# A change to a kernel

A Trainium2 kernel in raw Bass for eight cores. Each change is traced through the code before it is run; then its result is given, and at the end why.

## The inputs

From the reference program:

~~~python
D_MODEL = 1024
BATCH = 1
SEQ = 512
DEPTH = 1
FOX_HEADS = 16
FOX_HEAD_DIM = 64
FOX_WIDTH = FOX_HEADS * FOX_HEAD_DIM
Q_BLOCK = 128
FORGET_BIAS_CENTER = 3.0
GLA_HEADS = 4
GLA_KEY_DIM = D_MODEL // 2
GLA_VAL_DIM = D_MODEL
GLA_HK = GLA_KEY_DIM // GLA_HEADS
GLA_HV = GLA_VAL_DIM // GLA_HEADS
GLA_GATE_RANK = 16
GLA_GATE_NORMALIZER = 16.0
GLA_CHUNK = 64
SPLIT_SIZES = (FOX_WIDTH, FOX_WIDTH, FOX_WIDTH, FOX_HEADS,
               GLA_KEY_DIM, GLA_KEY_DIM, GLA_VAL_DIM, GLA_GATE_RANK, GLA_VAL_DIM,
               D_MODEL, D_MODEL)
IN_COLS = int(sum(SPLIT_SIZES))
SPLIT_POINTS = tuple(int(p) for p in np.cumsum(SPLIT_SIZES)[:-1])
PEER_HEADS = 8
PEER_NKEYS = 128
PEER_N_EXPERTS = PEER_NKEYS * PEER_NKEYS
PEER_QDIM = 256
PEER_HALF = PEER_QDIM // 2
PEER_TOPK = 16
PEER_TOKEN_CHUNK = 128
ALPHA = (2.0 * DEPTH) ** 0.25
BETA = (8.0 * DEPTH) ** -0.25
LN_EPS = 1e-5
RMS_EPS = 1e-6
kernel_name = 'fox_gla_peer_deepnorm_hybrid'
def setup_inputs(seed: int = 0) -> dict:
    key = jax.random.key(seed)
    ks = jax.random.split(key, 20)
    D = D_MODEL
    def nrm(k, shape, scale):
        return jax.random.normal(k, shape, jnp.float32) * scale
    x = nrm(ks[0], (BATCH, SEQ, D), 1.0)
    col_scale = (1.0, 1.0, BETA, 1.0, 1.0, 1.0, BETA, 1.0, 1.0, 1.0, 1.0)
    col_vec = jnp.concatenate([jnp.full((n,), s, jnp.float32) for n, s in zip(SPLIT_SIZES, col_scale)])
    w_in = nrm(ks[1], (DEPTH, D, IN_COLS), D ** -0.5) * col_vec
    b_fgate = FORGET_BIAS_CENTER + nrm(ks[2], (DEPTH, FOX_HEADS), 0.5)
    w_gla_g2 = nrm(ks[3], (DEPTH, GLA_GATE_RANK, GLA_KEY_DIM), GLA_GATE_RANK ** -0.5)
    b_gla_g2 = nrm(ks[4], (DEPTH, GLA_KEY_DIM), 0.1)
    gla_norm_g = 1.0 + nrm(ks[5], (DEPTH, GLA_HV), 0.05)
    w_br_fox = nrm(ks[6], (DEPTH, FOX_WIDTH, D), FOX_WIDTH ** -0.5 * BETA)
    w_br_gla = nrm(ks[7], (DEPTH, GLA_VAL_DIM, D), GLA_VAL_DIM ** -0.5 * BETA)
    w_o = nrm(ks[8], (DEPTH, D, D), D ** -0.5 * BETA)
    ln1_g = 1.0 + nrm(ks[9], (DEPTH, D), 0.05)
    ln1_b = nrm(ks[10], (DEPTH, D), 0.02)
    peer_wq = nrm(ks[11], (DEPTH, D, PEER_HEADS * PEER_QDIM), D ** -0.5)
    peer_subkeys = nrm(ks[12], (DEPTH, PEER_HEADS, 2, PEER_NKEYS, PEER_HALF), PEER_HALF ** -0.5)
    peer_u = nrm(ks[13], (DEPTH, PEER_N_EXPERTS, D), D ** -0.5)
    peer_v = nrm(ks[14], (DEPTH, PEER_N_EXPERTS, D), BETA)
    ln2_g = 1.0 + nrm(ks[15], (DEPTH, D), 0.05)
    ln2_b = nrm(ks[16], (DEPTH, D), 0.02)
    return {'x': x, 'w_in': w_in, 'b_fgate': b_fgate, 'w_gla_g2': w_gla_g2, 'b_gla_g2': b_gla_g2,
            'gla_norm_g': gla_norm_g, 'w_br_fox': w_br_fox, 'w_br_gla': w_br_gla, 'w_o': w_o,
            'ln1_g': ln1_g, 'ln1_b': ln1_b, 'peer_wq': peer_wq, 'peer_subkeys': peer_subkeys,
            'peer_u': peer_u, 'peer_v': peer_v, 'ln2_g': ln2_g, 'ln2_b': ln2_b}
def setup_inputs(seed=0):
    import zlib
    import numpy as np
    out = dict(_drawn_inputs(seed))
    spreads = {}
    factors = {'b_gla_g2': 3.095, 'gla_norm_g': 2.897, 'ln2_b': 2.86}
    for name, (base, spread) in spreads.items():
        noise = np.random.default_rng([zlib.crc32(name.encode()), seed]).standard_normal(out[name].shape)
        drawn = base * np.exp(spread * noise) if base else spread * noise
        out[name] = __import__('jax').numpy.asarray(drawn.astype(out[name].dtype))
    for name, factor in factors.items():
        out[name] = (out[name] * factor).astype(out[name].dtype)
    return out
~~~

## The kernel

This version passes the check below. Parts that the changes do not touch are left out, as marked.

~~~python
from contextlib import ExitStack
import concourse.bass as bass
from concourse import mybir
F32 = mybir.dt.float32
F32R = mybir.dt.float32r
BF16 = mybir.dt.bfloat16
U32 = mybir.dt.uint32
ALU = mybir.AluOpType
ACT = mybir.ActivationFunctionType
AX_X = mybir.AxisListType.X
CORES = 8
P = 128
D = 1024
T = 512
OWN = T // CORES
PAST = T - OWN
TB = T // P
KD = D // P
HALF = 512
COLS = 256
PIECE = KD // 2 * COLS
FOX_HEADS, FOX_DIM = 16, 64
PAIRS = FOX_HEADS // 2
GLA_HEADS, GLA_DK, GLA_DV = 4, 128, 256
SUB = 32
SUBS = OWN // SUB
GATE_NORM = 16.0
RANK = 16
PEER_HEADS, NKEYS, TOPK = 8, 128, 16
HEAD_GROUPS = PEER_HEADS // 2
PICKS = HEAD_GROUPS * TOPK
ALPHA = 2.0 ** 0.25
LN_EPS = 1e-5
RMS_EPS = 1e-6
MASKED = -1e30
LARGEST = 3.0e38
DECAY_CAP = 1e17
KB = 1024
ORDER = [(chunk[:-1], int(chunk[-1])) for chunk in """
    gk0 gq1 fq1 gq0 gk1 fq0 fq2 fk0 fq3 fv0 gog0 gog1 gog2 fk1 gog3 gv0 gv1 fv1 gv2 zg0 gv3 zg1 fk2 zg2 zg3 fk3 bg3
    fv2 bg2 zf0 zf1 bg0 fv3 bg1 zf3 zf2 bf0 bf1 bf2 bf3 wo0 wo1 wo2 wo3 wq0 wq1 wq2 wq3 wq4 wq5 wq6 wq7""".split()]
BY_KEY, BY_ROW, WHOLE = ("gk", "fk"), ("fv",), "wq"
AT = {chunk: n for n, chunk in enumerate(ORDER)}
BY_HALVES = ("bf", "wo")
def pieces():
    order = []
    for name, i in ORDER:
        if name not in BY_HALVES:
            order += [(name, i, 0), (name, i, 1)]
        elif i == 0:
            order += [(name, chunk, half) for half in range(2) for chunk in range(D // COLS)]
    return order
PIECE_ORDER = pieces()
PIECES = len(PIECE_ORDER)
SPLIT_PIECES = 2 * AT[WHOLE, 0]
BEHIND = {
# ... lines 57 to 65 left out
GLA_TURN_BEFORE = 6
EXTRAS = [[(step[:-1], int(step[-1])) for step in BEHIND.get(name + str(i), "").split()] for name, i in ORDER]
def unit_of(name, i, blk=0):
    return (name, 2 * i + blk) if name in BY_KEY + BY_ROW else (name, i if name in ("wo", "wq") else i // 2)
def units():
    begun, first, last = {}, {}, {}
    for n, (name, i, half) in enumerate(PIECE_ORDER):
        for blk in range(2):
            unit = unit_of(name, i, blk)
            begun.setdefault(unit, len(begun))
            first.setdefault(unit, n)
            last[unit] = n
    return begun, first, last
UNIT, FIRST_PIECE, LAST_PIECE = units()
DONE_ORDER = sorted(UNIT, key=lambda unit: (LAST_PIECE[unit], unit[1]))
FOLD_KINDS = ("gog", "zf", "zg", "gv")
GATE_KINDS = ("bf", "bg")
ENDING = [[unit for unit in DONE_ORDER if LAST_PIECE[unit] // 2 == n] for n in range(len(ORDER))]
RING = 4
RAW, MORE_RAW = 6, 4
SPLIT, MORE_SPLIT = 4, 2
RAWS, SPLITS = RAW + MORE_RAW, SPLIT + MORE_SPLIT
GV_END = 2 * AT["gv", 3] + 2
def behind_step(step):
    return 2 * next(n for n, steps in enumerate(EXTRAS) if (step, 0) in steps) + 2
def places(last, count, more):
    held = {s: None for s in range(count)}
    place, before = [], []
    for n in range(last):
        held.update({count + s: GV_END - 1 for s, since in enumerate(more) if since == n})
        s = min(held, key=lambda s: (-1 if held[s] is None else held[s], s))
        place.append(s)
        before.append(held[s])
        held[s] = n
    return place, before
PLACE, BEFORE = places(SPLIT_PIECES + RAWS, RAW,
                       [behind_step("gla_norm") + SPLITS] * 2 + [behind_step("gla_turn") + SPLITS] * 2)
PLACE += range(RAWS, RAWS + PIECES - len(PLACE))
BEFORE += [SPLIT_PIECES - 1] * (PIECES - len(BEFORE))
RAW_KB = [128 + 4 * s for s in range(RAW)] + [192, 104, 84, 88] + [152 + 4 * s for s in range(2 * SPLIT)]
PART, PART_BEFORE = places(SPLIT_PIECES, SPLIT, [GV_END + SPLIT - 1] * MORE_SPLIT)
LEAD = {
    "gq0": 5, "gk1": 0, "fq2": 3, "fk0": 5, "gog0": 5, "gog1": 0, "gog2": 2, "gog3": 6, "gv1": 1, "gv2": 6, "zg0": 5,
    "zg1": 1, "fk2": 5, "zg2": 5, "zg3": 5, "fk3": 6, "bg3": 1, "fv2": 1, "bg2": 6, "zf0": 5, "zf1": 0, "bg0": 6,
    "fv3": 6, "zf3": 6, "zf2": 6, "bf0": 2, "bf2": 3, "bf3": 2, "wo0": 0, "wo1": 2, "wo2": 2, "wo3": 2,
}
SPLIT_AT, done = [], 0
for n, (name, i) in enumerate(ORDER):
    upto = max(done, min(2 * n + 2 + LEAD.get(name + str(i), SPLIT), SPLIT_PIECES))
    SPLIT_AT.append(range(done, upto))
    done = upto
GATHERS = [(group, k) for group in range(HEAD_GROUPS) for k in range(TOPK)]
TILES, TILES_KB, TILE_KB = 14, 64, 8
BATCHES = [(group, first, first + 4) for group in range(HEAD_GROUPS) for first in range(0, TOPK, 4)]
BATCHES[-1:] = [(HEAD_GROUPS - 1, TOPK - 4, TOPK - 2), (HEAD_GROUPS - 1, TOPK - 2, TOPK - 1), (HEAD_GROUPS - 1, TOPK - 1, TOPK)]
MOST = 4
ROUTED_FIRST = 2
ROUTE_BEFORE = {1: 2, 3: 3}
START_WARMING, WARMING = 4, 3
X1_BANK = (7, 5)
WO_BANK = (6, 7, 4, 5)
class Steps:
    def __init__(self, eng, sem):
        self.eng, self.sem, self.total = eng, sem, 0
    def did(self, instruction):
        instruction.then_inc(self.sem, 1)
        self.total += 1
        return self.total
    def then(self, instruction):
        self.did(instruction)
        self.eng.wait_ge(self.sem, self.total)
def decoder_layer(nc, xT, x_rows, x_own, key_bias, w_pieces, w_small, b_fgate, w_g2, b_g2, gla_g, ln1_cols, subkeys,
                  uv_tab, ln2_g, ln2_b, out):
    c8 = nc.dram_tensor("c8_scratch", (FOX_HEADS, T), F32).ap()
    with ExitStack() as ctx:
        ctx.enter_context(nc.allow_non_contiguous_dma(reason="small parameter loads"))
        def sem(name):
            return ctx.enter_context(nc.semaphore(name))
        origin = (nc.sbuf_base + 31) // 32 * 32
        def at(name, shape, dt, kb):
            size = 2 if dt == BF16 else 4
            for n in shape[1:]:
                size *= n
            start = origin + int(kb * KB)
            assert start + size <= 229344, (name, start + size)
            return nc.alloc_sbuf_tensor_at(name, shape, dt, offset=start)
        XRAW = at("xT_raw", [P, KD, T], F32, 0)
        FK = at("fox_kT", [P, PAIRS, T], F32, 0)
        RRAW = at("x_rows_raw", [P, TB, D], F32, 16)
        FV = at("fox_v", [P, TB, D], F32, 16)
        XH = at("xT_hi", [P, KD, T], F32R, 32)
        XL = at("xT_lo", [P, KD, T], F32R, 48)
        RH = at("x_rows_hi", [P, TB, D], F32R, 64)
        RL = at("x_rows_lo", [P, TB, D], F32R, 80)
        pr = [at(f"probs{b}", [P, T], F32, 64 + 2 * b) for b in range(2)]
        PT = [at(f"probsT{b}", [P, TB, P], F32, 68 + 2 * b) for b in range(2)]
        FS = at("foxT_parts", [P, PAIRS, P], F32R, 72)
        ZF = at("fox_gate", [P, D], F32, 76)
        ZG = at("gla_gate", [P, D], F32, 80)
        OG = at("out_gate", [OWN, D], F32, 84)
        GO = at("gla_rows", [OWN, D], F32, 88)
        BR = at("fox_rows_gated", [P, D], F32, 92)
        GK = at("gla_kT", [P, GLA_HEADS, T], F32, 96)
        BS = at("decay_sum", [P, GLA_HEADS, T], F32, 104)
        MG = at("gla_rows_gated", [P, D], F32, 96)
        WR = at("w_o_rows", [P, D], F32, 100)
        gn_row = at("gla_norm_rows", [OWN, GLA_DV], F32, 92)
        squares = at("gla_squares", [OWN, D], F32, 104)
        GS = at("glaT_parts", [P, KD, P], F32R, 108)
# ... lines 175 to 177 left out
        AXS = at("gla_tokens_parts", [P, GLA_HEADS, KD, P], F32R, 112)
        raw = [at(f"piece_raw{s}", [P, PIECE], F32, RAW_KB[s]) for s in range(RAWS)]
        hi = [at(f"piece_hi{s}", [P, PIECE], F32R, 152 + 4 * s if s < SPLIT else 112 + 4 * (s - SPLIT))
              for s in range(SPLITS)]
        lo = [at(f"piece_lo{s}", [P, PIECE], F32R, 168 + 4 * s if s < SPLIT else 120 + 4 * (s - SPLIT))
              for s in range(SPLITS)]
        XS = at("x_own_parts", [P, KD, P], F32R, 184)
        BQ = at("fox_q_blocks", [P, PAIRS, P], F32, 188)
        QR = at("q_rows", [P, D], F32, 192)
        GQR = at("gla_q_rows", [P, HALF], F32, 192)
# ... lines 188 to 197 left out
        ATH = at("gla_scores_hi", [P, TB, COLS], F32R, 96)
        ATL = at("gla_scores_lo", [P, TB, COLS], F32R, 100)
        cb = [at(f"c_rows{b}", [P, T], F32, 196 + 2 * b) for b in range(2)]
        ones = at("ones", [P, T], F32, 196)
        QT = at("q_tilde", [P, GLA_HEADS, OWN], F32, 200)
        QI = at("q_inter", [P, GLA_HEADS, OWN], F32, 201)
        KO = at("k_own", [P, SUBS, GLA_HEADS, OWN], F32, 202)
        fold_tmp = [at(f"fold_lo{b}", [OWN, HALF], F32, 200 + 2 * b) for b in range(2)]
        ident = at("ident", [P, P], F32, 204)
        FF = at("fold", [P, P], F32, 204.5)
        fold_bf = at("fold_bf", [OWN, P], BF16, 205)
        mask_bf = at("mask_bf", [OWN, OWN], BF16, 205.25)
        maskT = at("maskT", [P, OWN], F32, 205.375)
        iota = at("iota", [P, TOPK], F32, 205.625)
        bf_col = at("b_fgate_col", [FOX_HEADS, 1], F32, 205.6875)
        bg_col = at("b_g2_col", [P, GLA_HEADS], F32, 205.71875)
# ... lines 214 to 224 left out
        MS = at("mergedT_parts", [P, KD, P], F32R, 32)
        XN = at("x_own_rows", [P, D], F32, 36)
# ... lines 227 to 232 left out
        XA = at("x1_scaled", [P, HALF], F32, 36)
        Y = at("y", [P, HALF], F32, 38)
        stats2 = at("ln2_stats", [P, 2, 6], F32, 56)
        sk = at("subkeysT", [P, 2 * PEER_HEADS, NKEYS], F32, 0)
        PQ = [at(f"peer_q_rows{b}", [P, HALF], F32, 8 + 2 * b) for b in range(2)]
        qT = [at(f"peer_qT{b}", [P, 2, 2, OWN], F32, 12 + b) for b in range(2)]
        left = at("scores_left", [P, 2, NKEYS], F32, 14)
        cand = at("candidates", [P, TOPK, TOPK], F32, 15)
        cand8 = at("candidates_of_8", [P, 8, 8], F32, 22)
        cleft = at("candidates_left", [P, TOPK * TOPK], F32, 16)
        pick = [at(f"pick{p}", [P, TOPK, TOPK], F32, 17 + p) for p in range(2)]
        top_v = at("top_values", [P, 2, TOPK], F32, 19)
        top_i = at("top_places", [P, 2, TOPK], U32, 19.125)
        top_f = at("top_places_f", [P, 2, TOPK], F32, 19.25)
        best = at("best_values", [P, HEAD_GROUPS, TOPK], F32, 19.375)
        pos = at("best_places", [P, TOPK], U32, 19.625)
        pos_ab = at("best_ab", [P, 2, TOPK], U32, 19.6875)
        pos_f = at("best_ab_f", [P, 2, TOPK], F32, 19.8125)
        exp_ij = at("expert_ij", [P, 2, TOPK], F32, 19.9375)
        expert = at("expert", [P, PICKS], U32, 20.125)
        gate = at("gate", [P, HEAD_GROUPS, TOPK], F32, 20.375)
        gsum = at("gate_sum", [P, HEAD_GROUPS], F32, 20.625)
        dots = at("u_dots", [P, HEAD_GROUPS, TOPK], F32, 20.75)
        coef = at("coefficients", [P, HEAD_GROUPS, TOPK], F32, 21)
        sel = [at(f"select{b}", [P, MOST, OWN], F32, 24 + b) for b in range(2)]
        u_junk = [at(f"u_products{b}", [P, D], F32, (60, 32)[b]) for b in range(2)]
        tiles = [at(f"gathered{s}", [P, 2 * D], F32, TILES_KB + TILE_KB * s) for s in range(TILES)]
        PS = [ctx.enter_context(nc.psum_tensor(f"bank{b}", [P, HALF], F32)) for b in range(8)]
        names = """
            consts_made params_loaded kbias_loaded rows_loaded xh_made xl_made rh_made rl_made xs_made act_step
            dve_step misc_hi misc_lo misc_full misc_copied misc_folded pre_full gg_made ff_ln_made ff_min_made c8_made
            c8_stored g_abs_made g_ln_made g_min_made decay_made hi_made lo_dve lo_pool piece_used past_decay own_diff
            own_exp copied past_keys own_ready gq_full gq_read at_full at0_made ath_made atl_made ax_full axh_made
            axl_made fq_full bq_made s_full sneg_made exp_done p_normed t_full pt_made pv_full foxh_made foxl_made
            fv_made fold_lo fold_done sq_made ssq_var ssq_std gla_normed gates_ready gla_gated gt_full gsh_made
            gsl_made m_made mt_full msh_made msl_made wo_full h1_made z_made late_loaded x1r_full var_made std_made
            x1_made x1t_full sk_loaded qt_full qt_made sc_full sc_read best_made gate_exp idx_made gate_made gelu_made
            sel_made u_used v_used half_stats stats_shared xa_made gn_loaded ln2_loaded ln2_full ln2_made var2_made
            std2_made y_made y_stored x1t_act x1t_dve""".split()
        S = {name: sem(name) for name in names}
        x_loaded = [sem(f"x_loaded{part}") for part in range(4)]
        raw_loaded = [sem(f"raw_loaded{s}") for s in range(max(PLACE) + 1)]
        cb_loaded = [sem(f"cb_loaded{b}") for b in range(2)]
        tile_loaded = [sem(f"tile_loaded{s}") for s in range(TILES)]
        FOLD = {unit: n for n, unit in enumerate(u for u in DONE_ORDER if u[0] in FOLD_KINDS)}
        COPIED = {unit: n for n, unit in enumerate(u for u in DONE_ORDER if u[0] not in FOLD_KINDS + GATE_KINDS + BY_ROW)}
        GATED = {unit: n for n, unit in enumerate(u for u in DONE_ORDER if u[0] in GATE_KINDS)}
        piece_places = raw + wq_more
        def loaded(eng, n):
            earlier = [m for m in range(n) if PLACE[m] == PLACE[n]]
            eng.wait_ge(raw_loaded[PLACE[n]], 16 * (len(earlier) + 1))
        def gathered(eng, n):
            eng.wait_ge(tile_loaded[n % TILES], 16 * (n // TILES + 1))
        def wait_unit(eng, unit):
            eng.wait_ge(S["piece_used"], LAST_PIECE[unit] + 1)
            return PS[UNIT[unit] % RING]
        def wait_read(eng, unit):
            name, i = unit
            if name in FOLD_KINDS:
                eng.wait_ge(S["fold_done"], FOLD[unit] + 1)
            elif name in GATE_KINDS:
                eng.wait_ge(S["m_made"], GATED[unit] + 1)
            elif name in BY_ROW:
                eng.wait_ge(S["fv_made"], i + 1)
            else:
                eng.wait_ge(S["copied"], COPIED[unit] + 1)
        block = ctx.enter_context(nc.Block())
        @block.sync
        def _(sp):
            def after(n):
                if n == 2 * AT["gk", 1] + 1:
                    sp.dma_start(RRAW[:, :, :], x_rows.rearrange("(b p) d -> p b d", p=P)).then_inc(S["rows_loaded"], 16)
                if n == 2 * AT["bf", 3] + 1:
                    sp.wait_ge(S["piece_used"], 2 * AT["fv", 3] + 2)
                    for dst, src in ((XN[0:OWN, :], x_own), (XN[OWN:P, :], x_own), (ln_cols[:, :, :], ln1_cols)):
                        sp.dma_start(dst, src).then_inc(S["late_loaded"], 16)
                    for j, src in enumerate((ln2_g, ln2_b)):
                        sp.dma_start(ln2_rows[:, j, :], src).then_inc(S["ln2_loaded"], 16)
                if n == 2 * AT["wq", 1] + 1:
                    sp.wait_ge(S["s_full"], PAIRS)
                    sp.dma_start(sk[:, :, :], subkeys).then_inc(S["sk_loaded"], 16)
            def load_x(part):
                k = slice(2 * part, 2 * part + 2)
                sp.dma_start(XRAW[:, k, :], xT.rearrange("(k p) t -> p k t", p=P)[:, k, :]).then_inc(x_loaded[part], 16)
            for n in range(PIECES):
                if n == 0:
                    load_x(0)
                elif n == 1:
                    load_x(1)
                    load_x(2)
                elif n == 2:
                    load_x(3)
                    sp.dma_start(w_misc[:, :, :], w_small).then_inc(S["params_loaded"], 16)
                    sp.dma_start(bf_col[:, :], b_fgate).then_inc(S["params_loaded"], 16)
                    sp.dma_start(bg_col[:, :], b_g2).then_inc(S["params_loaded"], 16)
                    sp.dma_start(wg2[:, :], w_g2).then_inc(S["params_loaded"], 16)
                    sp.dma_start(kbias[:, :], key_bias.to_broadcast([FOX_HEADS, T])).then_inc(S["kbias_loaded"], 16)
                if BEFORE[n] is not None:
                    if PLACE[n] >= RAW + 2 and BEFORE[n] == GV_END - 1:
                        sp.wait_ge(S["gt_full"], 1)
                    elif PLACE[n] >= RAW and BEFORE[n] == GV_END - 1:
                        sp.wait_ge(S["sq_made"], GLA_HEADS)
                        sp.wait_ge(S["bq_made"], 3)
                    elif PLACE[n] < RAWS and BEFORE[n] < SPLIT_PIECES:
                        sp.wait_ge(S["lo_dve"], BEFORE[n] + 1)
                        sp.wait_ge(S["lo_pool"], BEFORE[n] + 1)
                    else:
                        sp.wait_ge(S["piece_used"], BEFORE[n] + 1)
                sp.dma_start(piece_places[PLACE[n]][:, :], w_pieces[n, :, :]).then_inc(raw_loaded[PLACE[n]], 16)
                after(n)
            sp.wait_ge(S["y_made"], 1)
            sp.dma_start(out.rearrange("t (h c) -> h t c", h=2), Y[:, :]).then_inc(S["y_stored"], 16)
            sp.wait_ge(S["y_stored"], 16)
        SHARE = 5 * COLS // 2
        CONSTS = 10 + 1 + 3 + 2 + 3
        ONE_MADE = 7
        @block.gpsimd
        def _(pool):
            made = Steps(pool, S["consts_made"])
            made.did(pool.memset(ident[:, :], 0.0))
            made.did(pool.memset(FF[:, :], 0.0))
            made.did(pool.memset(fold_bf[:, :], 0.0))
            made.did(pool.memset(mask_bf[:, :], 0.0))
            made.did(pool.memset(maskT[:, :], 1.0))
            made.did(pool.memset(ones[:, :], 1.0))
            made.did(pool.memset(one_col[:, :], 1.0))
            made.did(pool.memset(eps_col[:, :], LN_EPS))
            made.did(pool.memset(BS[:, :, OWN:OWN + 1], 0.0))
            made.then(pool.memset(ff_sum[:, OWN:OWN + 1], 0.0))
            def diagonal(m, base, cols):
                return pool.affine_select(out=m[:, :], in_=m[:, :], compare_op=ALU.not_equal, fill=1.0, base=base,
                                          pattern=[[-1, cols]], channel_multiplier=1)
            made.did(diagonal(ident, 0, P))
            for base in (0, OWN, -OWN):
                made.then(diagonal(FF, base, P))
            for base in (0, OWN):
                made.then(diagonal(fold_bf, base, P))
            made.did(pool.affine_select(out=mask_bf[:, :], in_=mask_bf[:, :], compare_op=ALU.is_ge, fill=MASKED,
                                        base=0, pattern=[[-1, OWN]], channel_multiplier=1))
            made.did(pool.affine_select(out=maskT[0:OWN, :], in_=maskT[0:OWN, :], compare_op=ALU.is_ge, fill=0.0,
                                        base=0, pattern=[[1, OWN]], channel_multiplier=-1))
            made.did(pool.iota(iota[:, :], pattern=[[1, TOPK]], base=0, channel_multiplier=0,
                               allow_small_or_imprecise_dtypes=True))
            assert made.total == CONSTS
            for n in range(SPLIT_PIECES):
                pool.wait_ge(S["hi_made"], n + 1)
                r, s = raw[PLACE[n]], PART[n]
                pool.tensor_tensor(lo[s][:, SHARE:], r[:, SHARE:], hi[s][:, SHARE:].bitcast(F32), ALU.subtract
                                   ).then_inc(S["lo_pool"], 1)
                if n == 2 * AT["fk", 0]:
                    pool.wait_ge(S["misc_full"], 1)
                    pool.memset(BQ[:, :, :], 0.0).then_inc(S["bq_made"], 1)
            for n, (g, k) in enumerate(GATHERS):
                if n < TILES:
                    here = [RAW_KB.index(kb) for kb in range(TILES_KB + TILE_KB * n, TILES_KB + TILE_KB * (n + 1), 4) if kb in RAW_KB]
                    last = max([m for m in range(PIECES) if PLACE[m] in here] + [SPLIT_PIECES - 1])
                    pool.wait_ge(S["piece_used"], last + 1)
                else:
                    pool.wait_ge(S["v_used"], n - TILES + 1)
                if k == 0 or (g, k) == (0, 8):
                    pool.wait_ge(S["idx_made"], 1 if (g, k) == (0, 0) else g + 2)
                place = expert[:, g * TOPK + k:g * TOPK + k + 1]
                pool.indirect_dma_start(out=tiles[n % TILES][:, :], out_offset=None, in_=uv_tab,
                                        in_offset=bass.IndirectOffsetOnAxis(ap=place, axis=0)
                                        ).then_inc(tile_loaded[n % TILES], 16)
        @block.scalar
        def _(act):
            steps = Steps(act, S["act_step"])
            def round_piece(n):
                loaded(act, n)
                if PART_BEFORE[n] is not None:
                    act.wait_ge(S["piece_used"], PART_BEFORE[n] + 1)
                act.activation(hi[PART[n]][:, :], raw[PLACE[n]][:, :], ACT.Copy).then_inc(S["hi_made"], 1)
            act.wait_ge(S["consts_made"], ONE_MADE)
            act.activation(spare[:, :], one_col[:, :], ACT.Copy)
            for k in range(KD):
                act.wait_ge(x_loaded[k // 2], 16)
                act.activation(XH[:, k, :], XRAW[:, k, :], ACT.Copy).then_inc(S["xh_made"], 1)
                if k == 1:
                    round_piece(0)
                if k == 5:
                    round_piece(1)
            round_piece(2)
# ... lines 416 to 420 left out
            def load_c(u):
                for e in range(2):
                    act.dma_start(cb[u % 2][e * OWN:(e + 1) * OWN, :], c8[2 * u + e:2 * u + e + 1, :].to_broadcast([OWN, T])
                                  ).then_inc(cb_loaded[u % 2], 16)
            def evacuate(name, i):
# ... lines 426 to 446 left out
                elif name in FOLD_KINDS:
# ... lines 448 to 452 left out
                    act.activation(fold_tmp[f % 2][:, :], bank[OWN:P, :], ACT.Copy,
                                   scale=GLA_DK ** -0.5 if name == "gv" else 1.0).then_inc(S["fold_lo"], 1)
            def extra(name, i):
                if name == "misc":
# ... lines 457 to 519 left out
                elif name == "values":
                    act.wait_ge(S["pv_full"], i + 1)
                    for e in range(2):
                        r = slice(e * OWN, (e + 1) * OWN)
                        ins = act.activation(FS[r, i, 0:OWN], PS[6 + i % 2][r, r], ACT.Copy)
                    ins.then_inc(S["foxh_made"], 1)
                elif name == "gla_norm":
                    act.dma_start(gn_row[:, :], gla_g.to_broadcast([OWN, GLA_DV])).then_inc(S["gn_loaded"], 16)
# ... lines 528 to 570 left out
            def behind(chunk):
                for unit in ENDING[chunk]:
                    evacuate(*unit)
                for e in EXTRAS[chunk]:
                    extra(*e)
# ... lines 576 to 580 left out
            def gate_exp(g):
                act.wait_ge(S["best_made"], g + 1)
                act.activation(gate[:, g, :], gate[:, g, :], ACT.Exp, accum_out=gsum[:, g:g + 1]
                               ).then_inc(S["gate_exp"], 1)
# ... lines 585 to 589 left out
            for b, (g, first, end) in enumerate(BATCHES):
                if b in ROUTE_BEFORE:
                    gate_exp(ROUTE_BEFORE[b])
                act.wait_ge(S["u_used"], g * TOPK + end)
                act.activation(coef[:, g, first:end], dots[:, g, first:end], ACT.Gelu).then_inc(S["gelu_made"], 1)
            act.wait_ge(S["gelu_made"], len(BATCHES))
            act.activation(spare[:, :], one_col[:, :], ACT.Sqrt)
            act.wait_ge(S["half_stats"], 1)
# ... lines 598 to 601 left out
        def _(pe):
            BY_NUMBER = {n: unit for unit, n in UNIT.items()}
            def unit_bank(unit, piece):
                n = UNIT[unit]
                if n >= RING and FIRST_PIECE[unit] == piece:
                    wait_read(pe, BY_NUMBER[n - RING])
                return PS[n % RING]
            def by_key(n, name, i, half):
                s = PART[n]
                for blk in range(2):
                    bank = unit_bank((name, 2 * i + blk), n)
                    for kk in range(4):
                        k, c = 4 * half + kk, slice(kk * COLS + blk * P, kk * COLS + (blk + 1) * P)
                        for part, (w, x) in enumerate(((hi, XH), (hi, XL), (lo, XH))):
                            mm = pe.matmul(bank[:, :], w[s][:, c], x[:, k, :], start=(k == 0 and part == 0),
                                           stop=(k == KD - 1 and part == 2))
                mm.then_inc(S["piece_used"], 1)
# ... lines 619 to 648 left out
            OPERAND = {"gq": XS, "fq": XS, "gog": XS, "zf": XS, "zg": XS, "bf": FS, "bg": GS, "wo": MS}
# ... lines 650 to 675 left out
            READY = {"gq": ("xs_made", 2), "gv": ("axl_made", TB), "bf": ("foxl_made", PAIRS // 2), "bg": ("gsl_made", 1)}
# ... lines 677 to 831 left out
            for n in range(PIECES):
# ... lines 833 to 852 left out
                elif name == WHOLE:
                    own_whole(n, name, i, half)
                else:
                    own(n, name, i, half)
                if n % 2:
                    for e in EXTRAS[n // 2]:
                        extra(*e)
            for n in range(len(UNIT) - RING, len(UNIT)):
                wait_read(pe, BY_NUMBER[n])
            pe.wait_ge(S["ln2_loaded"], 32)
            for j in range(2):
                for half in range(2):
                    mm = pe.matmul(PS[1 + j][half * OWN:(half + 1) * OWN, :], maskT[0:1, :],
                                   ln2_rows[0:1, j, half * HALF:(half + 1) * HALF], start=True, stop=True)
                mm.then_inc(S["ln2_full"], 1)
            pe.wait_ge(S["xa_made"], 2)
            pe.matmul(PS[0][:, :], ident[:, :], XA[:, :], start=True, stop=False, skip_group_check=True)
            for b, (g, first, end) in enumerate(BATCHES):
                pe.wait_ge(S["sel_made"], b + 1)
                for k in range(first, end):
                    n = g * TOPK + k
                    gathered(pe, n)
                    for half in range(2):
                        mm = pe.matmul(PS[0][half * OWN:(half + 1) * OWN, :], sel[b % 2][:, k - first, :],
                                       tiles[n % TILES][:, D + half * HALF:D + (half + 1) * HALF], start=False,
                                       stop=n == len(GATHERS) - 1, skip_group_check=True)
                    mm.then_inc(S["v_used"], 1)
        @block.vector
        def _(dve):
            steps = Steps(dve, S["dve_step"])
            def rest(n):
                dve.wait_ge(S["hi_made"], n + 1)
                s = PART[n]
                dve.tensor_tensor(lo[s][:, 0:SHARE], raw[PLACE[n]][:, 0:SHARE], hi[s][:, 0:SHARE].bitcast(F32), ALU.subtract
                                  ).then_inc(S["lo_dve"], 1)
            for k in range(KD):
                dve.wait_ge(S["xh_made"], k + 1)
                dve.tensor_tensor(XL[:, k, :], XRAW[:, k, :], XH[:, k, :].bitcast(F32), ALU.subtract
                                  ).then_inc(S["xl_made"], 1)
                if k in (1, 5):
# ... lines 893 to 897 left out
            def add_parts(unit, dst, scale=1.0):
                f = FOLD[unit]
                bank = wait_unit(dve, unit)
                dve.wait_ge(S["fold_lo"], f + 1)
                dve.scalar_tensor_tensor(out=dst, in0=bank[0:OWN, :], scalar=scale, in1=fold_tmp[f % 2][:, :], op0=ALU.mult,
                                         op1=ALU.add).then_inc(S["fold_done"], 1)
                dve.wait_ge(S["fold_done"], f + 1)
            def evacuate(name, i):
                c = slice(i * HALF, (i + 1) * HALF)
                if name == "fv":
                    bank = wait_unit(dve, (name, i))
# ... lines 909 to 917 left out
                elif name in GATE_KINDS:
                    bank = wait_unit(dve, (name, i))
                    dve.wait_ge(S["gates_ready"], {"bg": 2, "bf": 3}[name])
                    rows, z = {"bg": (MG, ZG), "bf": (BR, ZF)}[name]
                    dve.tensor_tensor(rows[:, c], bank[:, :], z[:, c], ALU.mult).then_inc(S["m_made"], 1)
            def extra(name, i):
                if name == "misc_fold":
# ... lines 925 to 937 left out
                    dve.scalar_tensor_tensor(out=ff_sum[:, OWN:], in0=ff_sum[:, OWN:], scalar=float(FOX_DIM) ** 0.5,
                                             in1=kbias[:, OWN:], op0=ALU.mult, op1=ALU.add).then_inc(S["c8_made"], 1)
                elif name == "pre":
                    for h in range(GLA_HEADS):
# ... lines 942 to 961 left out
                elif name == "gla_decay":
# ... lines 963 to 973 left out
                    dve.wait_ge(S["own_exp"], 1)
                    dve.tensor_tensor(QI[:, :, :], QI[:, :, :], q, ALU.mult).then_inc(S["own_ready"], 1)
                    dve.wait_ge(S["own_exp"], 3)
                    dve.scalar_tensor_tensor(out=QT[:, :, :], in0=QT[:, :, :], scalar=DECAY_CAP, in1=q, op0=ALU.min,
                                             op1=ALU.mult).then_inc(S["gq_read"], 1)
                    for h in range(GLA_HEADS):
                        wait_read(dve, ("gk", h))
                    for a in range(SUBS):
                        ins = dve.scalar_tensor_tensor(out=KO[:, a, :, :], in0=KO[:, a, :, :], scalar=DECAY_CAP,
                                                       in1=GK[:, :, 0:OWN], op0=ALU.min, op1=ALU.mult)
                    ins.then_inc(S["own_ready"], 1)
                    dve.wait_ge(S["past_decay"], 1)
                    dve.tensor_tensor(BS[:, :, OWN:], BS[:, :, OWN:], GK[:, :, OWN:], ALU.mult).then_inc(S["past_keys"], 1)
                elif name == "gla_scores":
                    dve.wait_ge(S["at_full"], 1)
# ... lines 989 to 1017 left out
                elif name == "exp":
                    b = i % 2
                    dve.wait_ge(S["exp_done"], i + 1)
                    steps.then(dve.reciprocal(rinv[b][:, :], rsum[b][:, :]))
                    dve.tensor_scalar(pr[b][:, :], pr[b][:, :], rinv[b][:, 0:1], None, ALU.mult).then_inc(S["p_normed"], 1)
                elif name == "values":
                    dve.wait_ge(S["foxh_made"], i + 1)
                    for e in range(2):
                        r = slice(e * OWN, (e + 1) * OWN)
                        ins = dve.tensor_tensor(FS[r, i, OWN:P], PS[6 + i % 2][r, r], FS[r, i, 0:OWN].bitcast(F32), ALU.subtract)
                    ins.then_inc(S["foxl_made"], 1)
                elif name == "gla_norm":
                    dve.wait_ge(S["sq_made"], GLA_HEADS)
                    dve.tensor_scalar(ssq[:, :], ssq[:, :], 1.0 / GLA_DV, RMS_EPS, ALU.mult, ALU.add).then_inc(S["ssq_var"], 1)
                    dve.wait_ge(S["ssq_std"], 1)
                    steps.then(dve.reciprocal(ssq[:, :], ssq[:, :]))
                    dve.wait_ge(S["gn_loaded"], 16)
                    for h in range(GLA_HEADS):
                        c = slice(h * GLA_DV, (h + 1) * GLA_DV)
                        dve.scalar_tensor_tensor(out=GO[:, c], in0=GO[:, c], scalar=ssq[:, h:h + 1], in1=gn_row[:, :],
                                                 op0=ALU.mult, op1=ALU.mult).then_inc(S["gla_normed"], 1)
                elif name == "gates" and i == 0:
                    dve.wait_ge(S["gla_normed"], GLA_HEADS)
                    dve.wait_ge(S["gates_ready"], 1)
                    dve.tensor_tensor(GO[:, :], GO[:, :], OG[:, :], ALU.mult).then_inc(S["gla_gated"], 1)
                elif name == "gla_turn":
                    dve.wait_ge(S["gsh_made"], 1)
# ... lines 1045 to 1051 left out
                elif name == "wo_fold":
# ... lines 1053 to 1055 left out
                    dve.scalar_tensor_tensor(out=H1[:, c], in0=XN[:, c], scalar=ALPHA, in1=PS[WO_BANK[i]][:, 0:COLS],
                                             op0=ALU.mult, op1=ALU.add).then_inc(S["h1_made"], 1)
                    dve.wait_ge(S["h1_made"], i + 1)
                    steps.did(dve.bn_stats(stats[:, i, :], H1[:, c]))
                elif name == "x1":
                    moments(stats, "var_made", "std_made")
                    for half in range(2):
                        c = slice(half * HALF, (half + 1) * HALF)
                        dve.tensor_scalar(X1[:, c], H1[:, c], mv[:, 0:1], rstd[:, 0:1], ALU.subtract, ALU.mult
                                          ).then_inc(S["z_made"], 1)
                    dve.wait_ge(S["x1t_full"], 2)
                    for k in range(KD // 2, KD):
                        kk = k - KD // 2
                        dve.tensor_scalar(X1T[:, k, :], PS[5][:, kk * OWN:(kk + 1) * OWN], ln_cols[:, 0, k:k + 1],
                                          ln_cols[:, 1, k:k + 1], ALU.mult, ALU.add).then_inc(S["x1t_dve"], 1)
                elif name == "peer_scores" and i < ROUTED_FIRST:
                    route(i)
            def moments(parts, var_sem, std_sem):
                dve.wait_ge(S["dve_step"], steps.total)
                dve.bn_aggr(mv[:, :], parts[:, :, :].rearrange("p a s -> p (a s)")).then_inc(S[var_sem], 1)
                dve.wait_ge(S[std_sem], 1)
                steps.then(dve.reciprocal(rstd[:, :], rstd[:, :]))
            def route(g):
                sc = [PS[4 + g % 2][:, a * NKEYS:(a + 1) * NKEYS] for a in range(2)]
                c = cand[:, :, :].rearrange("p a b -> p (a b)")
                bv = best[:, g, :]
                def done(step):
                    dve.wait_ge(S["dve_step"], step)
                def decode(first, last, wide):
                    k, keys = slice(first, last), slice(0, wide)
                    shape = [P, last - first, wide]
                    done(steps.total)
                    dve.tensor_scalar(pos_ab[:, 0, k], pos[:, k], wide.bit_length() - 1, None, ALU.logical_shift_right)
                    steps.then(dve.tensor_scalar(pos_ab[:, 1, k], pos[:, k], wide - 1, None, ALU.bitwise_and))
                    steps.then(dve.tensor_copy(pos_f[:, :, k], pos_ab[:, :, k]))
                    marked = [steps.did(dve.tensor_tensor(
                        pick[a][:, k, keys], pos_f[:, a, k].unsqueeze(2).to_broadcast(shape),
                        iota[:, keys].unsqueeze(1).to_broadcast(shape), ALU.is_equal)) for a in range(2)]
                    picked = []
                    for a in range(2):
                        done(marked[a])
                        picked.append(steps.did(dve.tensor_tensor(pick[a][:, k, keys], pick[a][:, k, keys],
                                                                  top_f[:, a, keys].unsqueeze(1).to_broadcast(shape), ALU.mult)))
                    for a in range(2):
                        done(picked[a])
                        ins = dve.tensor_reduce(exp_ij[:, a, k], pick[a][:, k, keys], AX_X, ALU.add)
                    steps.then(ins)
                    dve.scalar_tensor_tensor(out=expert[:, g * TOPK + first:g * TOPK + last], in0=exp_ij[:, 0, k],
                                             scalar=float(NKEYS), in1=exp_ij[:, 1, k], op0=ALU.mult, op1=ALU.add
                                             ).then_inc(S["idx_made"], 1)
                def pair(wide):
                    shape = [P, wide, wide]
                    return steps.did(dve.tensor_tensor(
                        cand[:, 0:wide, 0:wide] if wide == TOPK else cand8[:, :, :],
                        top_v[:, 0, 0:wide].unsqueeze(2).to_broadcast(shape),
                        top_v[:, 1, 0:wide].unsqueeze(1).to_broadcast(shape), ALU.add))
                dve.wait_ge(S["sc_full"], g + 1)
                found = [steps.did(dve.max(top_v[:, a, 0:8], sc[a])) for a in range(2)]
                done(found[0])
                dve.max_index(top_i[:, 0, 0:8], top_v[:, 0, 0:8], sc[0])
                done(found[1])
                if g == 0:
                    paired = pair(8)
                    placed = steps.did(dve.max_index(top_i[:, 1, 0:8], top_v[:, 1, 0:8], sc[1]))
                    c8 = cand8[:, :, :].rearrange("p a b -> p (a b)")
                    done(paired)
# ... lines 1122 to 1126 left out
                    decode(0, 8, 8)
                else:
                    steps.did(dve.max_index(top_i[:, 1, 0:8], top_v[:, 1, 0:8], sc[1]))
                for a in range(2):
                    ins = dve.match_replace(left[:, a, :], top_v[:, a, 0:8], sc[a], -LARGEST)
                ins.then_inc(S["sc_read"], 1)
                dve.wait_ge(S["sc_read"], g + 1)
                for a in range(2):
                    ins = dve.max(top_v[:, a, 8:16], left[:, a, :])
                steps.then(ins)
                paired = pair(TOPK)
                for a in range(2):
                    ins = dve.max_index(top_i[:, a, 8:16], top_v[:, a, 8:16], left[:, a, :])
                placed = steps.did(ins)
                done(paired)
                found = steps.did(dve.max(bv[:, 0:8], c))
# ... lines 1143 to 1150 left out
                decode(8 if g == 0 else 0, TOPK, TOPK)
                dve.tensor_scalar(gate[:, g, :], bv, bv[:, 0:1], None, ALU.subtract).then_inc(S["best_made"], 1)
            def behind(chunk):
                name, i = ORDER[chunk]
                if (name, i) == ("fv", 0):
                    dve.wait_ge(S["rl_made"], TB)
                for unit in ENDING[chunk]:
                    evacuate(*unit)
                for e in EXTRAS[chunk]:
                    extra(*e)
# ... lines 1161 to 1165 left out
            def normalise(g):
                dve.wait_ge(S["gate_exp"], g + 1)
                steps.then(dve.reciprocal(gsum[:, g:g + 1], gsum[:, g:g + 1]))
                dve.tensor_scalar(gate[:, g, :], gate[:, g, :], gsum[:, g:g + 1], None, ALU.mult).then_inc(S["gate_made"], 1)
            def weigh(b):
                g, first, end = BATCHES[b]
# ... lines 1172 to 1182 left out
                if b >= 2:
                    before = BATCHES[b - 2]
                    dve.wait_ge(S["v_used"], before[0] * TOPK + before[2])
                shape = [P, end - first, OWN]
                dve.tensor_tensor(sel[b % 2][:, 0:end - first, :], coef[:, g, first:end].unsqueeze(2).to_broadcast(shape),
                                  FF[:, 0:OWN].unsqueeze(1).to_broadcast(shape), ALU.mult).then_inc(S["sel_made"], 1)
            for g in range(ROUTED_FIRST):
                normalise(g)
            dve.wait_ge(S["x1_made"], 2)
            for half in range(2):
                r, c = slice(half * OWN, (half + 1) * OWN), slice(half * HALF, (half + 1) * HALF)
                dve.tensor_scalar(XA[r, :], X1[r, c], ALPHA, None, ALU.mult).then_inc(S["xa_made"], 1)
            for b in range(len(BATCHES)):
                if b in ROUTE_BEFORE:
                    route(ROUTE_BEFORE[b])
                    normalise(ROUTE_BEFORE[b])
                weigh(b)
            dve.wait_ge(S["v_used"], len(GATHERS))
            dve.bn_stats(stats2[:, 0, :], PS[0][:, :]).then_inc(S["half_stats"], 1)
            dve.wait_ge(S["half_stats"], 1)
# ... lines 1203 to 1208 left out
            dve.scalar_tensor_tensor(out=Y[:, :], in0=Y[:, :], scalar=rstd[:, :], in1=lb2[:, :], op0=ALU.mult,
                                     op1=ALU.add).then_inc(S["y_made"], 1)
def kernel(**inputs):
    import numpy as np
    import concourse.bacc as bacc
    from concourse.bass_utils import run_bass_kernel_spmd as run
    def arr(name):
        return np.asarray(inputs[name])[0]
    x = arr("x")
    w_in = arr("w_in")
    sizes = [1024, 1024, 1024, 16, 512, 512, 1024, 16, 1024, 1024, 1024]
# ... lines 1220 to 1251 left out
    args = [nc.dram_tensor(f"in_{name}", a.shape, mybir.dt.from_np(a.dtype), kind="ExternalInput").ap()
            for name, a in per_core[0].items()]
    out = nc.dram_tensor("out_0", (OWN, D), F32, kind="ExternalOutput").ap()
# ... lines 1255 to 1258 left out
~~~

## The check

Each version is built for the chip and then run in the instruction-level simulator with its race detector on. The run must end, and the outputs must be finite and agree with the reference within bounds. A version can fail by a data race, a semaphore race, a deadlock, NaN or inf, wrong values, a read of memory that it has not written, or a refusal by the build. The simulator fills memory that was never written with NaN and refuses most reads of bytes that still belong to an earlier tile.

## Change 1, to the kernel above

~~~diff
--- before.py
+++ after.py
@@ -117,7 +117,7 @@
 GATHERS = [(group, k) for group in range(HEAD_GROUPS) for k in range(TOPK)]
 TILES, TILES_KB, TILE_KB = 14, 64, 8
 BATCHES = [(group, first, first + 4) for group in range(HEAD_GROUPS) for first in range(0, TOPK, 4)]
-BATCHES[-1:] = [(HEAD_GROUPS - 1, TOPK - 4, TOPK - 2), (HEAD_GROUPS - 1, TOPK - 2, TOPK - 1), (HEAD_GROUPS - 1, TOPK - 1, TOPK)]
+APART = len(GATHERS) - 4
 MOST = 4
 ROUTED_FIRST = 2
 ROUTE_BEFORE = {1: 2, 3: 3}
@@ -283,6 +283,8 @@
             eng.wait_ge(raw_loaded[PLACE[n]], 16 * (len(earlier) + 1))
         def gathered(eng, n):
             eng.wait_ge(tile_loaded[n % TILES], 16 * (n // TILES + 1))
+        def gathered_v(eng, n):
+            eng.wait_ge(tile_loaded[n % TILES], 16 * (n // TILES + (2 if n >= APART else 1)))
         def wait_unit(eng, unit):
             eng.wait_ge(S["piece_used"], LAST_PIECE[unit] + 1)
             return PS[UNIT[unit] % RING]
@@ -392,7 +394,14 @@
                 if k == 0 or (g, k) == (0, 8):
                     pool.wait_ge(S["idx_made"], 1 if (g, k) == (0, 0) else g + 2)
                 place = expert[:, g * TOPK + k:g * TOPK + k + 1]
-                pool.indirect_dma_start(out=tiles[n % TILES][:, :], out_offset=None, in_=uv_tab,
+                width = 2 * D if n < APART else D
+                pool.indirect_dma_start(out=tiles[n % TILES][:, 0:width], out_offset=None, in_=uv_tab[:, 0:width],
+                                        in_offset=bass.IndirectOffsetOnAxis(ap=place, axis=0)
+                                        ).then_inc(tile_loaded[n % TILES], 16)
+            for n in range(APART, len(GATHERS)):
+                g, k = GATHERS[n]
+                place = expert[:, g * TOPK + k:g * TOPK + k + 1]
+                pool.indirect_dma_start(out=tiles[n % TILES][:, D:], out_offset=None, in_=uv_tab[:, D:],
                                         in_offset=bass.IndirectOffsetOnAxis(ap=place, axis=0)
                                         ).then_inc(tile_loaded[n % TILES], 16)
         @block.scalar
@@ -871,7 +880,7 @@
                 pe.wait_ge(S["sel_made"], b + 1)
                 for k in range(first, end):
                     n = g * TOPK + k
-                    gathered(pe, n)
+                    gathered_v(pe, n)
                     for half in range(2):
                         mm = pe.matmul(PS[0][half * OWN:(half + 1) * OWN, :], sel[b % 2][:, k - first, :],
                                        tiles[n % TILES][:, D + half * HALF:D + (half + 1) * HALF], start=False,
~~~

### Trace

1. The diff, hunk by hunk.
   - Constants: the line `BATCHES[-1:] = ...` goes and `APART = len(GATHERS) - 4` comes in. This touches the batch list, hence `sel`, `coef`, `sel_made` and `gelu_made`.
   - Helpers: `gathered_v(eng, n)` is added. It waits on `tile_loaded[n % TILES]` with a second form of the count.
   - Pool: the gathers from `APART` on copy only columns 0 to D of `uv_tab` into columns 0 to D of a tile. A second loop then copies columns D to 2D. Both add 16 to `tile_loaded[n % TILES]`.
   - Tensor queue: `gathered(pe, n)` becomes `gathered_v(pe, n)`.

2. The batch list. `range(0, TOPK, 4)` over four groups gives 16 batches, and the last is (3, 12, 16). The removed line had turned that one into three, making 18. The scalar loop and the vector loop both enumerate `BATCHES`, the tensor loop does so too, and `act.wait_ge(S["gelu_made"], len(BATCHES))` now asks for 16 after 16 increments. `sel` holds `MOST = 4` columns of `OWN`, and `end - first` is 4 in the last batch. `ROUTE_BEFORE = {1: 2, 3: 3}` names batches 1 and 3, which keep their numbers. The counts agree.

3. The reuse of `sel`. Batch 15 uses `sel[1]` and waits for `before = BATCHES[13]`, which is (3, 4, 8), so `v_used >= 56`. The tensor queue increments `v_used` once per k, so 56 means that the matmuls of n = 55 are complete. The last reader of `sel[1]` is therefore finished.

4. Which gathers are split. `len(GATHERS)` is 64, so `APART` is 60. The split gathers are n = 60, 61, 62, 63, in slots 4, 5, 6, 7. `n // TILES` is 4 for each, since 56 // 14 is 4 and 63 // 14 is 4. These are exactly the four of batch 15.

5. Does the second write of a tile have a release of its old contents? For n = 60 the first loop runs `pool.wait_ge(S["v_used"], n - TILES + 1)`, which is 47, and so covers n = 46, the former user of slot 4. For n = 63 it is 50, covering n = 49 in slot 7. The second loop comes later on the same queue, after all these waits. The V columns of 46 to 49 have been read by then. The U columns of those tiles were read before `sel` of their batch was made: the scalar engine's `act.wait_ge(S["u_used"], g * TOPK + end)` stands before the coefficients, and the matmuls wait for `sel_made`. No old reader is overtaken.

6. The indices. Gathers of group 3 are preceded, at (3, 0), by `idx_made >= 5`. `decode` gives two increments for group 0 and one each for groups 1 to 3, so five is reached after group 3's places are written. The second loop reads the same `expert` columns 60 to 63, behind that wait. They are not written again afterwards in the printed lines.

7. The operands. The destinations are `[P, D]` slices at columns 0 and D of an F32 tile, both in bounds. `uv_tab[:, 0:width]` and `uv_tab[:, D:]` have a row step of 2 * D elements. The index must step whole table rows although the slice is D wide. The second also starts D elements into a row. The builder's handling of a sliced source is in no printed line, so this remains an open risk and not a finding.

8. The semaphore values for slot 4, by hand. Gathers n = 4, 18, 32 and 46 each add 16, reaching 64. Each of them is complete before the next is issued, since the pool waits for `v_used` of the previous one and the tensor queue waits for its load before those matmuls. Then n = 60's U copy takes the count from 64 to 80, and n = 60's V copy takes it from 80 to 96. `gathered_v` asks for 16 * (4 + 2) = 96, the complete sum. `gathered` still asks for 16 * (4 + 1) = 80.
   For n = 59, slot 3, `gathered_v` gives 16 * (4 + 1) = 80, the old value, and only one copy feeds that round. That part is unchanged.

9. Is 96 a sound wait? Both copies must give all their 16 increments for it, and nothing else increments slot 4 later. The tensor read of columns D to 2D is covered.

10. Is 80 a sound wait for the U columns? Between the U copy of n = 60 and its V copy the pool queue issues the U copies of 61, 62 and 63. Those steps wait for `v_used` 48, 49 and 50. None of these concerns the U copy of n = 60, and the second loop has no wait at all:
    `for n in range(APART, len(GATHERS)):` ... `.then_inc(tile_loaded[n % TILES], 16)`.
    Both copies can thus be in flight together. The Trainium skill's DMA page says that 16 SDMA engines finish independently and each posts +1, and that two DMAs in flight on one semaphore can meet a wait with the later one's early completions. For instance, 12 engines of the U copy and 4 increments of the V copy bring 64 to 80 with U rows missing.

11. Can being on one queue restore the order? The same page says that two DMAs on one engine or queue are not ordered in their writes, and nothing orders across the 16 engines. A strongly ordered increment covers its own engine only, so an engine that is ahead may count twice while another has not counted at all. Queue order does not close the question.

12. Who waits for 80? The reader of the U columns is in `weigh`, partly left out. The printed parts fix most of it: `gathered` remains defined with its value of 80, the tensor queue no longer uses it, `u_used` must be raised before the gelu of each batch, and `weigh(b)` is the vector-side work over `BATCHES[b]` with `u_junk` and `dots`. The diff leaves `weigh` unchanged, so its wait for n = 60 to 63 stays at the one-copy count. A wait for 96 there would have had to deadlock the passing version, where slot 4 ends at 80. The ambiguous wait therefore exists for slots 4, 5, 6 and 7.

13. Does anything force the V copy to come after the U wait? The vector queue's `u_used` gates the scalar engine, and the pool never waits for `u_used`. For slots 5 and 6 the V copies follow the same way. For slot 7, n = 63, three V copies lie between its U and V copies, again without a wait.

14. Deadlock test. The V copies need no wait, `v_used` 50 is reached from batches before batch 15, and 96 is reached when both copies land. No cycle appears.

15. Weighing. The batch list, the slot reuse, the indices and the tensor wait all hold. The sliced indirect source is possible trouble that no printed line decides. The one fault that follows from the lines is that the wait at 80 on `tile_loaded[4..7]` can be met by increments of two unordered copies. It has the form of a semaphore race, with a stale read of the U columns as its consequence. The forecast is that the race detector reports the semaphore first.

Verdict before the run: it fails with a semaphore race (chance of passing: 13 in 100).

### Result

The version was refused by the build.

~~~text
AssertionError: indirect_dma_start: the indexed AP [[2048, 16384], [1, 1024]] (in_ when in_offset is given, out when out_offset is given) must be contiguous. The chip reads each indexed row at base + index * (product of the sizes after the offset axis) and ignores the AP's strides. Index a contiguous view instead, for example flatten the tensor and multiply the indices by the real row stride.
  line 1264, in kernel: decoder_layer(nc, *args, out)
  line 351, in decoder_layer: @block.gpsimd
  line 398, in _: pool.indirect_dma_start(out=tiles[n % TILES][:, 0:width], out_offset=None, in_=uv_tab[:, 0:width],
~~~

## Trying a fix

Step 7 left the sliced source open, and it is the refusal: uv_tab[:, 0:width] has the pattern [[2048, 16384], [1, 1024]]. The chip would step index * 1024, so expert e would fetch the half row at e * 1024 instead of e * 2048. The branch in the first loop sets it off; uv_tab[:, D:] has the same slip. A repair can index a contiguous view of 32768 rows of 1024, with row 2e for U and 2e + 1 for V. Those eight index columns per partition are made after group 3's decode, in the place of cand8, which the printed lines use for group 0 only, and a sixth idx_made count guards them. Steps 8 to 13 also hold: two unordered copies share tile_loaded[4..7], so 80 may be reached with U bytes missing. The V copies get their own semaphores, leaving weigh's likely wait at 80 sound.

~~~diff
--- before.py
+++ after.py
@@ -240,4 +240,5 @@
         cand = at("candidates", [P, TOPK, TOPK], F32, 15)
         cand8 = at("candidates_of_8", [P, 8, 8], F32, 22)
+        half_row = at("expert_half_rows", [P, 2, 4], U32, 22)
         cleft = at("candidates_left", [P, TOPK * TOPK], F32, 16)
         pick = [at(f"pick{p}", [P, TOPK, TOPK], F32, 17 + p) for p in range(2)]
@@ -275,4 +276,5 @@
         cb_loaded = [sem(f"cb_loaded{b}") for b in range(2)]
         tile_loaded = [sem(f"tile_loaded{s}") for s in range(TILES)]
+        v_loaded = [sem(f"v_loaded{s}") for s in range(len(GATHERS) - APART)]
         FOLD = {unit: n for n, unit in enumerate(u for u in DONE_ORDER if u[0] in FOLD_KINDS)}
         COPIED = {unit: n for n, unit in enumerate(u for u in DONE_ORDER if u[0] not in FOLD_KINDS + GATE_KINDS + BY_ROW)}
@@ -285,5 +287,8 @@
             eng.wait_ge(tile_loaded[n % TILES], 16 * (n // TILES + 1))
         def gathered_v(eng, n):
-            eng.wait_ge(tile_loaded[n % TILES], 16 * (n // TILES + (2 if n >= APART else 1)))
+            if n >= APART:
+                eng.wait_ge(v_loaded[n - APART], 16)
+            else:
+                gathered(eng, n)
         def wait_unit(eng, unit):
             eng.wait_ge(S["piece_used"], LAST_PIECE[unit] + 1)
@@ -385,4 +390,5 @@
                     pool.wait_ge(S["misc_full"], 1)
                     pool.memset(BQ[:, :, :], 0.0).then_inc(S["bq_made"], 1)
+            half_tab = uv_tab.rearrange("e (h d) -> (e h) d", h=2)
             for n, (g, k) in enumerate(GATHERS):
                 if n < TILES:
@@ -394,15 +400,18 @@
                 if k == 0 or (g, k) == (0, 8):
                     pool.wait_ge(S["idx_made"], 1 if (g, k) == (0, 0) else g + 2)
-                place = expert[:, g * TOPK + k:g * TOPK + k + 1]
-                width = 2 * D if n < APART else D
-                pool.indirect_dma_start(out=tiles[n % TILES][:, 0:width], out_offset=None, in_=uv_tab[:, 0:width],
+                if n == APART:
+                    pool.wait_ge(S["idx_made"], HEAD_GROUPS + 2)
+                if n < APART:
+                    place, width, table = expert[:, g * TOPK + k:g * TOPK + k + 1], 2 * D, uv_tab
+                else:
+                    place, width, table = half_row[:, 0, n - APART:n - APART + 1], D, half_tab
+                pool.indirect_dma_start(out=tiles[n % TILES][:, 0:width], out_offset=None, in_=table,
                                         in_offset=bass.IndirectOffsetOnAxis(ap=place, axis=0)
                                         ).then_inc(tile_loaded[n % TILES], 16)
             for n in range(APART, len(GATHERS)):
-                g, k = GATHERS[n]
-                place = expert[:, g * TOPK + k:g * TOPK + k + 1]
-                pool.indirect_dma_start(out=tiles[n % TILES][:, D:], out_offset=None, in_=uv_tab[:, D:],
+                place = half_row[:, 1, n - APART:n - APART + 1]
+                pool.indirect_dma_start(out=tiles[n % TILES][:, D:], out_offset=None, in_=half_tab,
                                         in_offset=bass.IndirectOffsetOnAxis(ap=place, axis=0)
-                                        ).then_inc(tile_loaded[n % TILES], 16)
+                                        ).then_inc(v_loaded[n - APART], 16)
         @block.scalar
         def _(act):
@@ -1159,4 +1168,12 @@
                 steps.did(dve.max_index(pos[:, 8:16], bv[:, 8:16], cleft[:, :]))
                 decode(8 if g == 0 else 0, TOPK, TOPK)
+                if g == HEAD_GROUPS - 1:
+                    tail = slice(TOPK - 4, TOPK)
+                    dve.wait_ge(S["idx_made"], HEAD_GROUPS + 1)
+                    steps.then(dve.scalar_tensor_tensor(out=exp_ij[:, 0, tail], in0=exp_ij[:, 0, tail], scalar=float(NKEYS),
+                                                        in1=exp_ij[:, 1, tail], op0=ALU.mult, op1=ALU.add))
+                    for half in range(2):
+                        ins = dve.tensor_scalar(half_row[:, half, :], exp_ij[:, 0, tail], 2.0, float(half), ALU.mult, ALU.add)
+                    ins.then_inc(S["idx_made"], 1)
                 dve.tensor_scalar(gate[:, g, :], bv, bv[:, 0:1], None, ALU.subtract).then_inc(S["best_made"], 1)
             def behind(chunk):
~~~

The view is contiguous, and the largest index, 32767, is exact in fp32. The pool waits for idx_made 6 before gather 60, and the vector queue reaches it without gather 60, so no cycle appears. The U copy alone brings tile_loaded[4..7] to 80, and each V copy alone brings its semaphore to 16. Four more semaphores and a tile over cand8 are the new space. Left-out lines that use that place or the batch numbers remain the main risk. Chance of passing: 82 in 100.

The patched version passed the check.

The run confirms that the half-row view and its doubled indices build and give right values in the simulator; the patched version was not run on a chip. The patch cures the fault and keeps the split. Gather 60 now also waits for `idx_made` 6. The `v_loaded` semaphores were not tested alone, so the race they remove stays unproven, and the wait for 80 in `weigh` is an inference about left-out lines.

## Why change 1 failed

The message gives the rule that decides the case: an indirect gather addresses each row by its index times the product of the sizes after the offset axis, never by the strides. Before the change `in_=uv_tab` was passed whole, so the size of a row and the step between rows were equal. Gathers below `APART` still have that protection, even through the slice, because their width is the whole row.

On a chip. The build refuses this version, so no program exists and nothing reaches a chip.

The trace in hindsight. Step 7 stood at the right place and left it: "The builder's handling of a sliced source is in no printed line, so this remains an open risk and not a finding." It had already stated that the rows step 2 * D elements while the slice is D wide, but it did not ask whether the gather uses that step. The message answers that: the step is the product of the sizes after the offset axis, D elements here, so the mismatch that the step wrote down is the fault.

Steps 10 to 13 found two copies in flight on one `tile_loaded` semaphore, with a wait for 80. The Trainium skill's DMA page supports that concern, but the failing version was never simulated, so no run shows the race. The patched version does not have it, since its V copies count on `v_loaded`. Step 12 rests the U wait on `weigh`, which is partly left out. Step 15 ranked that race above the build check, which comes before any simulation, so the verdict foresaw a failure but named the wrong kind.

To carry over. When a change slices the table that an indirect DMA indexes, compare the product of the sizes after the offset axis with the row step. If they differ, the builder refuses it, and a contiguous view needs its indices scaled to its own rows.
